# A change to a kernel

A Trainium2 kernel in Tile. Each change is traced through the code before it is run; then its result is given, and at the end why.

## The inputs

From the reference program:

~~~python
D_MODEL = 1024
BATCH = 1
SEQ = 256
DEPTH = 1
MEM_LEN = 256
D_CONV = D_MODEL
CONV_KERNEL = 31
D_SHORT = D_MODEL
SHORT_KERNEL = 3
D_POOL = D_MODEL
POOL_WINDOWS = (2, 4, 8, 16)
N_POOL_GROUPS = 4
POOL_GROUP = D_POOL // N_POOL_GROUPS
N_BRANCHES = 3
D_IN_PROJ = 2 * D_CONV + 3 * D_SHORT + D_POOL + N_BRANCHES * D_MODEL
N_XHEADS = 4
XHEAD_DIM = D_MODEL // N_XHEADS
N_EXPERTS = 32
TOP_K = 4
D_EXPERT = D_MODEL
SWIGLU_LIMIT = 7.0
SWIGLU_ALPHA = 1.702
EXPERT_BLOCK = 128
DEEPNORM_ALPHA = float((2 * DEPTH) ** 0.25)
DEEPNORM_BETA = float((8 * DEPTH) ** -0.25)
LN_EPS = 1e-5
kernel_name = "hybrid_conv_pool_xattn_moe_deepnorm"
~~~

The reference program's inputs, by name, type and shape:

~~~text
x: float32 [1, 256, 1024]
mem: float32 [1, 256, 1024]
mem_ln_g: float32 [1024]
mem_ln_b: float32 [1024]
w_in: float32 [1, 1024, 9216]
b_in: float32 [1, 9216]
conv_a_w: float32 [1, 31, 1024]
conv_a_b: float32 [1, 1024]
ln_a_g: float32 [1, 1024]
ln_a_b: float32 [1, 1024]
w_a_out: float32 [1, 1024, 1024]
b_a_out: float32 [1, 1024]
conv_b_w: float32 [1, 3, 1024]
w_b_out: float32 [1, 1024, 1024]
pool_w: float32 [1, 4, 256, 256]
pool_scale: float32 [1, 1024]
w_mix_out: float32 [1, 1024, 1024]
ln1_g: float32 [1, 1024]
ln1_b: float32 [1, 1024]
w_xq: float32 [1, 1024, 1024]
w_xk: float32 [1, 1024, 1024]
w_xv: float32 [1, 1024, 1024]
w_xo: float32 [1, 1024, 1024]
ln2_g: float32 [1, 1024]
ln2_b: float32 [1, 1024]
router_w: float32 [1, 1024, 32]
router_b: float32 [1, 32]
w_gu: float32 [1, 32, 1024, 2048]
b_gu: float32 [1, 32, 2048]
w_down: float32 [1, 32, 1024, 1024]
b_down: float32 [1, 32, 1024]
ln3_g: float32 [1, 1024]
ln3_b: float32 [1, 1024]
~~~

## The kernel

This version passes the check below. Parts that the changes do not touch are left out, as marked.

~~~python
from contextlib import ExitStack
from collections import deque
import numpy as np
import concourse.bass as bass
import concourse.tile as tile
from concourse import mybir
from concourse.bass import ds
from concourse._compat import with_exitstack
FP = mybir.dt.float32
FR = mybir.dt.float32r
BF = mybir.dt.bfloat16
I32 = mybir.dt.int32
AF = mybir.ActivationFunctionType
OP = mybir.AluOpType
AX = mybir.AxisListType.X
PSUM = bass.MemoryType.PSUM
D = 1024
T = 256
NE = 32
TAPS = 31
CAP = 64
ALPHA = float(2.0 ** 0.25)
EPS = 1e-5
LIMIT = 7.0
SWISH = 1.702
WINS = (2, 4, 8, 16)
PC = {}
_n = 0
for _name, _w in (("b_in", 72), ("conv_a", 8 * TAPS), ("conv_a_b", 8), ("ln_a_g", 8), ("ln_a_b", 8),
                  ("b_a_out", 8), ("conv_b", 24), ("pool_scale", 8), ("inv", 64), ("mem_g", 8), ("mem_b", 8),
                  ("ln2_g", 8), ("ln2_b", 8), ("router", 256), ("router_b", 32), ("b_gu", 512)):
    PC[_name] = _n
    _n += _w
NPAR = _n
NPAR1 = PC["router"]
NATIVE_IN = ()
POOL_AFTER = (3, 6)
def dense_order():
# ... lines 39 to 42 left out
    for i in range(8):
        o += [("in", 24 + i), ("in", 32 + i), ("in", 16 + i)]
        if i in POOL_AFTER:
            o.append(("pool", POOL_AFTER.index(i)))
    o += [("xv", (kp, 0)) for kp in range(4)]
    for i in range(8):
        o += [("b_out", i), ("in", 56 + i), ("in", 64 + i)]
    o += [("in", 48 + i) for i in range(8)]
    o += [("xk", i) for i in range(8)]
    o += [("a_out", i) for i in range(8)]
    o += [("mix", (kp, h)) for h in range(2) for kp in range(4)]
    o += [("xv", (kp, 1)) for kp in range(4)]
    o += [("xq", i) for i in range(8)]
    o += [("xo", (0, 0)), ("xo", (0, 1)), ("xo", (1, 0)), ("xo", (1, 1)),
          ("xo", (2, 0)), ("xo", (3, 0)), ("xo", (2, 1)), ("xo", (3, 1))]
    return o
ORDER = dense_order()
NU = len(ORDER)
NATIVE = {u for u, (k, a) in enumerate(ORDER) if k in ("xk", "xv") or (k == "in" and a in NATIVE_IN)}
RA, RE, RB = 5, 4, 12
UW = 2048
NR = RA + RE + RB
NW = NE * 12
RING_AT = tuple(range(28, 28 + 4 * 2 * RA, 4)) + tuple(range(106, 106 + 3 * 2 * RE, 3))
SLACK = 4
AHEAD = 4
ASLACK = 0
EARLY_BG = True
MEM_AT = 8
class Paced:
    def __init__(self, engine, clock, key):
        self._e, self._c, self._k = engine, clock, key
    def __getattr__(self, name):
        f = getattr(self._e, name)
        def call(*args, **kw):
            o = kw.get("out", args[0] if args else None)
            n = 1
            for x in o.shape[1:]:
                n *= x
            if self._k == "pe":
                rate = n / 2400.0
                if name == "transpose":
                    t = rate * 2
                else:
                    t = rate if args[1].dtype == FR else 4 * rate
            elif self._k == "act":
                t = 0.2 + n / 1400.0
            else:
                src = kw.get("in_", args[1] if len(args) > 1 else None)
                if name in ("bn_stats", "tensor_reduce"):
                    n = 1
                    for x in src.shape[1:]:
                        n *= x
                fast = name in ("tensor_scalar", "tensor_copy")
                t = 0.13 + n * (0.00052 if fast else 0.00104)
            self._c[self._k] += t
            return f(*args, **kw)
        return call
@with_exitstack
def trunk(ctx, tc, xT, xn, mem, wd, wm, bdn, par, rows, out, upto=None):
    nc = tc.nc
    clock = {"pe": 6.0, "dve": 4.0, "act": 4.0, "step": 0, "hold": 0}
    POOL, SP = nc.gpsimd, nc.sync
    PE, DVE, ACT = (Paced(e, clock, k) for e, k in ((nc.tensor, "pe"), (nc.vector, "dve"), (nc.scalar, "act")))
    ctx.enter_context(tc.manual_schedule())
    perm = ctx.enter_context(tc.tile_pool(name="perm", bufs=1))
    ringA = ctx.enter_context(tc.tile_pool(name="ringA", bufs=1))
    dense = ExitStack()
    early = ExitStack()
    ep = early.enter_context(tc.tile_pool(name="early", bufs=1, side="right"))
    bp = dense.enter_context(tc.tile_pool(name="big", bufs=1))
    big = {k: None for k in range(9)}
    dp = dense.enter_context(tc.tile_pool(name="dense", bufs=1))
    pp = dense.enter_context(tc.tile_pool(name="dpsum", bufs=1, space=PSUM))
    def slot(k, shape, dt, name):
        return bp.tile(shape, dt, name=name, tag=f"b{k}")
    raw, whi, wlo = {}, {}, {}
    LOOK = 2
    def load(u):
        raw[u] = dp.tile([128, D], FP, name="raw", tag="raw", bufs=3)
        SP.dma_start(out=raw[u], in_=wd[u])
    x_lo = slot(0, [128, 8, T], FR, "x_lo")
    aconv = slot(1, [128, 8, T], FP, "aconv")
    bu_hi = slot(2, [128, 8, T], FR, "bu_hi")
    K = slot(3, [128, 8, T], FP, "K")
    pool1 = slot(4, [128, 2, 4, T], FR, "pool1")
    x_hi = slot(5, [128, 8, T], FR, "x_hi")
    bu_lo = slot(6, [128, 8, T], FR, "bu_lo")
    pool0 = slot(7, [128, 2, 4, T], FR, "pool0")
    pooled = [pool0, pool1]
    memT = slot(8, [128, 8, T], FP, "memT")
    x_raw = ep.tile([128, 8, T], FP, name="x_raw", tag="x_raw")
    cprod = ep.tile([128, 8, T], FP, name="cprod")
# ... lines 136 to 141 left out
    pt = perm.tile([128, NPAR], FP, name="par")
    SP.dma_start(out=pt[:, :NPAR1], in_=par[:, :NPAR1])
    load(2)
    memn = ep.tile([128, 2, D], FP, name="memn", tag="e1")
    def mem_load():
        SP.dma_start(out=memn, in_=mem.rearrange("(c p) d -> p c d", p=128))
    def pc(name, j, n=1):
        return pt[:, PC[name] + j:PC[name] + j + n]
    jp = dp.tile([128, 128], I32, name="jp", tag="z5")
    POOL.iota(jp, pattern=[[1, 128]], base=0, channel_multiplier=-1)
    ident = perm.tile([128, 128], FP, name="ident")
    DVE.tensor_scalar(ident, jp, 0.0, None, op0=OP.is_equal)
    ones = perm.tile([128, 128], FP, name="ones")
    DVE.memset(ones, 1.0 / D)
    dummy = perm.tile([128, 1], FP, name="dummy")
    eps = perm.tile([128, 1], FP, name="eps")
    DVE.memset(eps, EPS)
    onesb = perm.tile([128, 128], BF, name="onesb")
    DVE.memset(onesb, 1.0)
    below = perm.tile([128, 128], BF, name="below")
    DVE.tensor_scalar(below, jp, 0.0, None, op0=OP.is_gt)
    slots = perm.tile([128, CAP], FP, name="slots")
    POOL.iota(slots, pattern=[[1, CAP]], base=1, channel_multiplier=0, allow_small_or_imprecise_dtypes=True)
    def split(hi, lo, src):
        ACT.activation(hi, src, AF.Copy)
        DVE.tensor_tensor(lo, src, hi, op=OP.subtract)
    pend = []
    def split_late(hi, lo, src):
        pend.append(lambda: split(hi, lo, src))
    def run_pend():
        while pend:
            pend.pop(0)()
    def split_raw(u):
        if u in NATIVE:
            return
        whi[u] = dp.tile([128, D], FR, name="whi", tag="whi", bufs=3)
        wlo[u] = dp.tile([128, D], FR, name="wlo", tag="wlo", bufs=3)
        split(whi[u], wlo[u], raw[u])
    def tmp(name, dt=FP, w=T):
        return dp.tile([128, w], dt, name=name, tag="t1", bufs=6)
    def pd(name="pd"):
        return pp.tile([128, 512], FP, name=name, tag="pd", bufs=5)
    def ptile(name="pt"):
        return pp.tile([128, 512], FP, name=name, tag="pt", bufs=3)
    def mm_ch(u, hi, lo, rw):
        p = pd()[:, :T]
        if u in NATIVE:
            w = raw[u].rearrange("p (k c) -> p k c", k=8)
            for k in range(8):
                PE.matmul(p, w[:, k, :], rw[:, k, :], start=(k == 0), stop=(k == 7))
        else:
            h = whi[u].rearrange("p (k c) -> p k c", k=8)
            l = wlo[u].rearrange("p (k c) -> p k c", k=8)
            for k in range(8):
                PE.matmul(p, h[:, k, :], hi[:, k, :], start=(k == 0), stop=False)
                PE.matmul(p, h[:, k, :], lo[:, k, :], start=False, stop=False)
                PE.matmul(p, l[:, k, :], hi[:, k, :], start=False, stop=(k == 7))
        return p
    def mm_tok(u, acc, hi, lo, rw, kp, first, last):
        for c in range(2):
            for k in range(2):
# ... lines 203 to 206 left out
                if u in NATIVE:
                    PE.matmul(acc[c], rw[:, kk, ts], raw[u][:, ws], start=s, stop=e)
                else:
                    PE.matmul(acc[c], hi[:, kk, ts], whi[u][:, ws], start=s, stop=False)
                    PE.matmul(acc[c], hi[:, kk, ts], wlo[u][:, ws], start=False, stop=False)
                    PE.matmul(acc[c], lo[:, kk, ts], whi[u][:, ws], start=False, stop=e)
    bg = deque()
    later = {}
    def run_bg(limit):
        while urgent and clock["dve"] < limit:
            urgent.popleft()()
        while clock["dve"] < limit and conv_step():
            pass
        while bg and clock["dve"] < limit and clock["step"] >= clock["hold"]:
            fn, hold = bg.popleft()
            fn()
            if hold:
                clock["hold"] = clock["step"] + hold
    def flush_bg():
        while conv_step():
            pass
        while bg:
            bg.popleft()[0]()
    def bgadd(fn, hold=0):
        bg.append((fn, hold))
    def at(key, fn):
        later.setdefault(key, []).append(fn)
    def ln_rows(pool, j, **kw):
        r = pool.tile([128, 2, D], FP, name=f"rows{j}", **kw)
        for a in range(2):
            POOL.dma_start(out=r[:, a, :], in_=rows[2 * j + a:2 * j + a + 1, :].to_broadcast([128, D]))
        return r
    def ln_tiles(n):
        st = perm.tile([128, 2, 2, 6], FP, name=f"st{n}", tag="ln_st")
        mv = perm.tile([128, 2, 2], FP, name=f"mv{n}", tag="ln_mv")
        rs = perm.tile([128, 3, 2], FP, name=f"rs{n}", tag="ln_rs")
        return st, mv, rs
    def ln_part(t, c, h, st):
        DVE.bn_stats(out=st[:, c, h, :], in_=t[:, c, h * 512:(h + 1) * 512])
    def ln_scale(c, st, mv, rs, shift):
        c0, c1 = (c, c + 1) if c is not None else (0, 2)
        for k in range(c0, c1):
            DVE.bn_aggr(out=mv[:, k, :], in_=st[:, k])
        ACT.activation(rs[:, 0, c0:c1], mv[:, c0:c1, 1], AF.Sqrt, bias=eps)
        DVE.reciprocal(rs[:, 1, c0:c1], rs[:, 0, c0:c1])
        if shift:
            DVE.scalar_tensor_tensor(rs[:, 2, c0:c1], mv[:, c0:c1, 0], -1.0, rs[:, 1, c0:c1],
                                     op0=OP.mult, op1=OP.mult)
    def ln_apply(o, t, c, mv, rs, g, b):
        DVE.scalar_tensor_tensor(t[:, c, :], t[:, c, :], mv[:, c, 0:1], g, op0=OP.subtract, op1=OP.mult)
        DVE.scalar_tensor_tensor(o[:, c, :], t[:, c, :], rs[:, 1, c:c + 1], b, op0=OP.mult, op1=OP.add)
    def ln_unit(o, t, c, mv, rs, act):
        if act:
            ACT.activation(o[:, c, :], t[:, c, :], AF.Identity, scale=rs[:, 1, c:c + 1], bias=rs[:, 2, c:c + 1])
        else:
            DVE.tensor_scalar(o[:, c, :], t[:, c, :], mv[:, c, 0:1], rs[:, 1, c:c + 1],
                              op0=OP.subtract, op1=OP.mult)
    def transposed(src, evac):
        for j in range(4):
            p = ptile("tr").rearrange("p (d t) -> p d t", d=2)
            for c in range(2):
                for d in range(2):
                    k = 2 * j + d
                    PE.transpose(p[:, d, c * 128:(c + 1) * 128], src[:, c, k * 128:(k + 1) * 128], ident)
            evac(j, p)
    def mem_norm():
        st, mv, rs = ln_tiles(0)
        for c in range(2):
            for h in range(2):
                ln_part(memn, c, h, st)
        ln_scale(None, st, mv, rs, True)
        for c in range(2):
            ln_unit(memn, memn, c, mv, rs, True)
    def mem_transpose():
        def ev(j, p):
            for d in range(2):
                k = 2 * j + d
                ACT.activation(memT[:, k, :], p[:, d, :], AF.Identity, scale=pc("mem_g", k), bias=pc("mem_b", k))
        transposed(memn, ev)
    upad = [ep.tile([128, TAPS - 1 + T], FP, name=f"u{i}") for i in range(8)]
    for i in range(8):
        POOL.memset(upad[i][:, :TAPS - 1], 0.0)
    prods = {"n": 0}
    def conv_first(i):
        for j in (i, i + 1):
            ACT.activation(aconv[:, j, :], upad[j][:, 0:T], AF.Identity, bias=pc("conv_a_b", j),
                           scale=pc("conv_a", j * TAPS))
    def conv_prod(i, k):
        n = prods["n"]
        prods["n"] += 1
        if n == 0:
            prods["buf"] = [cprod, ep.tile([128, 8, T], FP, name="cprod", tag="x_raw")]
        n %= 8
        t = prods["buf"][n // 4][:, 2 * (n % 4):2 * (n % 4) + 2, :]
        for j in range(2):
            ACT.activation(t[:, j, :], upad[i + j][:, k:k + T], AF.Identity, scale=pc("conv_a", (i + j) * TAPS + k))
        prods[i, k] = t
    def conv_tap(i, k):
        if (i, k) in prods:
            a = aconv[:, i:i + 2, :]
            DVE.tensor_tensor(a, a, prods.pop((i, k)), op=OP.add)
            return
        for j in (i, i + 1):
            a = aconv[:, j, :]
            DVE.scalar_tensor_tensor(a, upad[j][:, k:k + T], pc("conv_a", j * TAPS + k), a, op0=OP.mult, op1=OP.add)
    ready, active, plan = deque(), deque(), deque()
    def conv_pair(i):
        ready.append((i, deque(range(TAPS))))
    def conv_plan():
        while len(active) < 2 and ready:
            active.append(ready.popleft())
        if active:
# ... lines 319 to 327 left out
    def conv_step():
        while len(plan) <= AHEAD and (active or ready):
            conv_plan()
        if not plan:
            return False
        i, k = plan.popleft()
        if k:
            conv_tap(i, k)
        if k == TAPS - 1:
            conv_sum(i)
        return True
    an_hi = an_lo = None
    csum = {}
    def conv_sum(i):
        if i == 0:
            csum["s"] = perm.tile([128, T], FP, name="csum", tag="lgT")
            DVE.tensor_tensor(csum["s"], aconv[:, 0], aconv[:, 1], op=OP.add)
        else:
            for j in range(2):
                DVE.tensor_tensor(csum["s"], csum["s"], aconv[:, i + j], op=OP.add)
    def ln_a():
# ... lines 349 to 353 left out
        def red(src):
            box["p"] = ptile("mean")[:, :T]
            PE.matmul(box["p"], ones, src(), start=True, stop=True)
        def center():
            for h in range(2):
                s = slice(4 * h, 4 * h + 4)
                DVE.tensor_tensor(aconv[:, s], aconv[:, s], box["p"][:, None, :].to_broadcast([128, 4, T]),
                                  op=OP.subtract)
                ACT.activation(sq[:, s], aconv[:, s], AF.Square)
        def tree():
            DVE.tensor_tensor(sq[:, 0:2], sq[:, 0:2], sq[:, 2:4], op=OP.add)
            DVE.tensor_tensor(sq[:, 4:6], sq[:, 4:6], sq[:, 6:8], op=OP.add)
            DVE.tensor_tensor(sq[:, 0:2], sq[:, 0:2], sq[:, 4:6], op=OP.add)
            DVE.tensor_tensor(sq[:, 0], sq[:, 0], sq[:, 1], op=OP.add)
        def fin():
            std = tmp("std")
            ACT.activation(std, box["p"], AF.Sqrt, bias=eps)
            DVE.reciprocal(std, std)
            box["r"] = std
        def quarter(h):
            s = slice(2 * h, 2 * h + 2)
            DVE.tensor_tensor(aconv[:, s], aconv[:, s], box["r"][:, None, :].to_broadcast([128, 2, T]), op=OP.mult)
            for i in range(2 * h, 2 * h + 2):
                ACT.activation(sq[:, i, :], aconv[:, i, :], AF.Sigmoid, bias=pc("ln_a_b", i), scale=pc("ln_a_g", i))
                DVE.tensor_scalar(aconv[:, i, :], aconv[:, i, :], pc("ln_a_g", i), pc("ln_a_b", i),
                                  op0=OP.mult, op1=OP.add)
        def finish(h):
            s = slice(2 * h, 2 * h + 2)
            DVE.tensor_tensor(aconv[:, s], aconv[:, s], sq[:, s], op=OP.mult)
            split(an_hi[:, s], an_lo[:, s], aconv[:, s])
        bgadd(lambda: red(lambda: csum["s"]))
        bgadd(center)
        bgadd(tree, 1)
        bgadd(lambda: red(lambda: sq[:, 0]))
        bgadd(fin)
        bgadd(lambda: quarter(0))
        for h in range(1, 4):
            bgadd(lambda h=h: quarter(h))
            bgadd(lambda h=h: finish(h - 1))
        bgadd(lambda: finish(3))
    PADW = 16
    wpad = [dp.tile([128, 2, PADW + T], FP, name=f"wp{i}", tag=f"z{i}") for i in (0, 1, 2, 5)]
# ... lines 396 to 399 left out
    def flush_urgent():
        while urgent:
            urgent.popleft()()
    def pool_in(c, p):
        g, j = divmod(c, 2)
        cur = wpad[3 * (g % 2)]
        ACT.activation(cur[:, j, PADW:], p, AF.Identity, bias=pc("b_in", 40 + c))
        if j == 0:
            return
# ... lines 409 to 411 left out
        def grow(k, n):
            src, dst = box["src"], wpad[1 + n % 2]
            DVE.tensor_tensor(dst[:, :, PADW:], src[:, :, PADW:], src[:, :, PADW - k:PADW - k + T], op=OP.add)
            box["src"] = dst
        def fin():
            src = box["src"]
            pf = box["pf"] = dp.tile([128, 2, T], FP, name="pf", tag="z4")
            DVE.scalar_tensor_tensor(pf, src[:, :, PADW:], 1.0 / win, cur[:, :, PADW:], op0=OP.mult, op1=OP.subtract)
            inv = pc("inv", g * 16, win)
            DVE.tensor_tensor(pf[:, :, :win], src[:, :, PADW:PADW + win],
                              inv[:, None, :].to_broadcast([128, 2, win]), op=OP.mult)
            DVE.tensor_tensor(pf[:, :, :win], pf[:, :, :win], cur[:, :, PADW:PADW + win], op=OP.subtract)
        def out():
            l = (g % 2) * 2
            split(pooled[g // 2][:, 0, l:l + 2], pooled[g // 2][:, 1, l:l + 2], box["pf"])
        k, n = 1, 0
        while k < win:
            urgent.append(lambda k=k, n=n: grow(k, n))
            k, n = 2 * k, n + 1
        urgent.append(fin)
        urgent.append(out)
    def mm_pool(u, h):
# ... lines 434 to 436 left out
        for j in range(4):
            p = pd()[:, :T]
            for k in range(2):
                s = (j // 2) * 2 + k
                PE.matmul(p, wh[:, j, k], pooled[h][:, 0, s], start=(k == 0), stop=False)
                PE.matmul(p, wh[:, j, k], pooled[h][:, 1, s], start=False, stop=False)
                PE.matmul(p, wl[:, j, k], pooled[h][:, 0, s], start=False, stop=(k == 1))
            c = 4 * h + j
            ACT.activation(m[:, c, :], p, AF.Identity, scale=pc("pool_scale", c))
    cpt = dp.tile([128, 2, 2 + T], FP, name="cp", tag="z3")
    POOL.memset(cpt[:, :, :2], 0.0)
    hold = {}
    def ev_gate_c(i, p):
        t = tmp("gc")
        ACT.activation(t, p, AF.Identity, bias=pc("b_in", 24 + i))
        hold["gc"] = t
    def ev_v(i, p):
        cv = cpt[:, i % 2, :]
        DVE.scalar_tensor_tensor(cv[:, 2:], p, pc("b_in", 32 + i), hold["gc"], op0=OP.add, op1=OP.mult)
        t = tmp("c3")
        w = lambda k: pc("conv_b", i * 3 + k)
        ACT.activation(t, cv[:, 0:T], AF.Identity, scale=w(0))
        DVE.scalar_tensor_tensor(t, cv[:, 1:1 + T], w(1), t, op0=OP.mult, op1=OP.add)
        DVE.scalar_tensor_tensor(t, cv[:, 2:2 + T], w(2), t, op0=OP.mult, op1=OP.add)
        hold["c3"] = t
    def ev_gate_b(i, p):
        t = tmp("bu")
        DVE.scalar_tensor_tensor(t, p, pc("b_in", 16 + i), hold["c3"], op0=OP.add, op1=OP.mult)
        split_late(bu_hi[:, i, :], bu_lo[:, i, :], t)
    state = {}
    def ev_q(i, p):
        h, j = divmod(i, 2)
        if j == 0:
            state["q", h] = dp.tile([128, 2, T], FP, name="q", tag=f"z{h % 2}")
        ACT.activation(state["q", h][:, j, :], p, AF.Copy, scale=1.0 / 16.0)
    def scores(h):
        q = state["q", h]
        sp = ptile("sc").rearrange("p (c m) -> p c m", c=2)
        for c in range(2):
            for kd in range(2):
                PE.matmul(sp[:, c, :], q[:, kd, c * 128:(c + 1) * 128], K[:, 2 * h + kd, :],
                          start=(kd == 0), stop=(kd == 1))
        mx = dp.tile([128, 4], FP, name="mx", tag="mx", bufs=2)
        DVE.tensor_reduce(out=mx[:, 0:2], in_=sp, axis=AX, op=OP.max, negate=True)
        pr = dp.tile([128, 2, T], FP, name="pr", tag=f"z{2 + h % 2}")
        for c in range(2):
            ACT.activation(pr[:, c, :], sp[:, c, :], AF.Exp, bias=mx[:, c:c + 1], accum_out=mx[:, 2 + c:3 + c])
        DVE.reciprocal(mx[:, 2:4], mx[:, 2:4])
        for c in range(2):
            DVE.tensor_scalar(pr[:, c, :], pr[:, c, :], mx[:, 2 + c:3 + c], None, op0=OP.mult)
        state["pr", h] = pr
    def prob_t(h):
        p = ptile("prT").rearrange("p (m t) -> p m t", m=2)
        for mc in range(2):
            for c in range(2):
                PE.transpose(p[:, mc, c * 128:(c + 1) * 128], state["pr", h][:, c, mc * 128:(mc + 1) * 128], ident)
        t = dp.tile([128, 2, T], FP, name="prTs", tag=f"z{4 + h % 2}")
        ACT.activation(t, p, AF.Copy)
        state["prT", h] = t
    def pv(h):
        t = state["prT", h]
        p = ptile("pv").rearrange("p (d t) -> p d t", d=2)
        for d in range(2):
            c0 = h * 256 + d * 128
            for mc in range(2):
                PE.matmul(p[:, d, :], state["V"][:, mc, c0:c0 + 128], t[:, mc, :], start=(mc == 0), stop=(mc == 1))
        split(state["o_hi"][:, 2 * h:2 * h + 2, :], state["o_lo"][:, 2 * h:2 * h + 2, :], p)
# ... lines 504 to 506 left out
    def router_fold():
        wb = tmp("wb").rearrange("p (k e) -> p k e", k=8)
        sh3 = [128, 8, NE]
        sw = tmp("sw")[:, :2 * NE].rearrange("p (a e) -> p a e", a=2)
        DVE.tensor_tensor(wb, rw, pc("ln2_b", 0, 8)[:, :, None].to_broadcast(sh3), op=OP.mult)
        DVE.tensor_tensor(rw, rw, pc("ln2_g", 0, 8)[:, :, None].to_broadcast(sh3), op=OP.mult)
        for a, src in enumerate((rw, wb)):
            DVE.tensor_reduce(out=sw[:, a, :], in_=src.rearrange("p k e -> p e k"), axis=AX, op=OP.add)
        state["sw"] = sw
    def router_sums():
        p = ptile("sw")[:, :2 * NE].rearrange("p (a e) -> p a e", a=2)
        PE.matmul(p, ones, state["sw"], start=True, stop=True)
        DVE.tensor_scalar(swg[:, 0, :], p[:, 0, :], float(D), None, op0=OP.mult)
        DVE.scalar_tensor_tensor(swg[:, 1, :], p[:, 1, :], float(D), pc("router_b", 0, NE), op0=OP.mult, op1=OP.add)
    def router_half(h):
        x1 = state["x1"]
        if h == 0:
            state["lp"] = ptile("lgT")
        rT = {}
        for j in (2 * h, 2 * h + 1):
            p = pd("tr").rearrange("p (d t) -> p d t", d=2)
            for d in range(2):
                for c in range(2):
                    k = 2 * j + d
                    PE.transpose(p[:, d, c * 128:(c + 1) * 128], x1[:, c, k * 128:(k + 1) * 128], ident)
            rT[j] = dp.tile([128, 2, T], FP, name="rT", tag=f"z{j}")
            ACT.activation(rT[j][:, 0], p[:, 0], AF.Copy)
            if h == 1:
                ln_part(x1, j - 2, 1, state["ln"][0])
            DVE.tensor_copy(out=rT[j][:, 1], in_=p[:, 1])
        for k in range(4 * h, 4 * h + 4):
            PE.matmul(state["lp"][:NE, :T], rw[:, k, :], rT[k // 2][:, k % 2], start=(k == 0), stop=(k == 7))
    def residual(base, acc, h, c):
        s = slice(h * 512, (h + 1) * 512)
        DVE.scalar_tensor_tensor(base[:, c, s], base[:, c, s], ALPHA, acc[c], op0=OP.mult, op1=OP.add)
    ring = {}
    pools = {"ra": ringA}
    def ring_place(n):
        k = n % NR
        p, k = ("ra", k) if k < RA else ("re", k - RA) if k < RA + RE else ("rb", k - RA - RE)
        return pools[p], f"{p}{k}"
    def ring_load(n, pool, tag, parts=1):
        ring[n] = pool.tile([128, UW], FP, name="ring", tag=tag)
        w = UW // parts
        return [lambda i=i: SP.dma_start(out=ring[n][:, i * w:(i + 1) * w], in_=wm[n, :, i * w:(i + 1) * w])
                for i in range(parts)]
    def sigm(p, arg, o):
        ACT.activation(o, p, AF.Sigmoid, bias=pc("b_in", arg))
        return o
    def evac(u, kind, arg, p):
        if kind == "in":
            if arg < 8:
                state["pa"] = p
            elif arg < 16:
                i = arg - 8
                sg = sigm(p, arg, tmp("sg"))
                DVE.scalar_tensor_tensor(upad[i][:, TAPS - 1:], state["pa"], pc("b_in", i), sg,
                                         op0=OP.add, op1=OP.mult)
                if i % 2 == 1:
                    conv_pair(i - 1)
                    if i == 7:
                        ln_a()
            elif arg < 24:
                ev_gate_b(arg - 16, p)
            elif arg < 32:
                ev_gate_c(arg - 24, p)
            elif arg < 40:
                ev_v(arg - 32, p)
            elif arg < 48:
                pool_in(arg - 40, p)
            elif arg < 56:
                sigm(p, arg, state["sa"][:, arg - 48, :])
            elif arg < 64:
                sg = sigm(p, arg, tmp("sb"))
                DVE.tensor_tensor(sg, state["yb"], sg, op=OP.mult)
                state["t"] = sg
            else:
                i = arg - 64
                sg = sigm(p, arg, tmp("sc"))
                DVE.tensor_tensor(m[:, i, :], m[:, i, :], sg, op=OP.mult)
                DVE.tensor_tensor(m[:, i, :], m[:, i, :], state["t"], op=OP.add)
        elif kind == "xk":
            ACT.activation(K[:, arg, :], p, AF.Copy)
        elif kind == "b_out":
            state["yb"] = p
        elif kind == "a_out":
            t = tmp("ya")
            DVE.scalar_tensor_tensor(t, p, pc("b_a_out", arg), state["sa"][:, arg, :], op0=OP.add, op1=OP.mult)
            DVE.tensor_tensor(m[:, arg, :], m[:, arg, :], t, op=OP.add)
            split_late(state["m_hi"][:, arg, :], state["m_lo"][:, arg, :], m[:, arg, :])
        elif kind == "xq":
            ev_q(arg, p)
    operand = {"in": lambda: (x_hi, x_lo, x_raw), "xk": lambda: (None, None, memT),
               "b_out": lambda: (bu_hi, bu_lo, None), "a_out": lambda: (an_hi, an_lo, None),
               "xq": lambda: (state["x1_hi"], state["x1_lo"], None)}
    def step(u):
        kind, arg = ORDER[u]
        clock["step"] = u
        if u + LOOK + 1 < NU:
            load(u + LOOK + 1)
        if u + LOOK < NU:
            split_raw(u + LOOK)
        run_pend()
# ... lines 610 to 616 left out
        elif kind == "pool":
            mm_pool(u, arg)
        else:
            kp, h = arg
            if kp == 0:
                state["acc", h] = [pd("acc") for _ in range(2)]
            acc = state["acc", h]
            if kind == "xv":
                if arg == (0, 0):
                    state["V"] = slot(4, [128, 2, D], FP, "V")
                mm_tok(u, acc, None, None, memT, kp, kp == 0, kp == 3)
                if kp == 3:
                    for c in range(2):
                        ACT.activation(state["V"][:, c, h * 512:(h + 1) * 512], acc[c], AF.Copy)
            else:
                hi, lo = (state["m_hi"], state["m_lo"]) if kind == "mix" else (state["o_hi"], state["o_lo"])
                mm_tok(u, acc, hi, lo, None, kp, kp == 0, kp == 3)
                if kp == 3:
                    if h == 0:
                        state["ln"] = ln_tiles(1 if kind == "mix" else 2)
                    for c in range(2):
                        residual(state["x1"], acc, h, c)
                    if kind == "mix" or h == 0:
                        for c in range(2):
                            ln_part(state["x1"], c, h, state["ln"][0])
        clock["dve"] = max(clock["dve"], clock["pe"] - 3.0)
        clock["act"] = max(clock["act"], clock["pe"] - 3.0)
        for f in later.pop(("post", u), []):
            f()
        run_bg(clock["pe"] + SLACK)
    first = {ka: u for u, ka in enumerate(ORDER)}
    at(("post", MEM_AT), mem_load)
    at(("post", MEM_AT + 4), mem_norm)
    at(("post", MEM_AT + 7), mem_transpose)
    for h in range(4):
        u = first["xq", 2 * h + 1]
        at(("post", u + 1), lambda h=h: scores(h))
        at(("post", u + 3), lambda h=h: prob_t(h))
        at(("post", u + 4), lambda h=h: pv(h))
    def ln1_tail():
        x1, (st, mv, rs), r = state["x1"], state["ln"], state["rows1"]
        ln_scale(None, st, mv, rs, False)
        for c in range(2):
            ln_apply(x1, x1, c, mv, rs, r[:, 0, :], r[:, 1, :])
    def ln1_transpose():
        hi = slot(1, [128, 8, T], FR, "x1_hi")
        lo = slot(2, [128, 8, T], FR, "x1_lo")
        state["x1_hi"], state["x1_lo"] = hi, lo
        transposed(state["x1"], lambda j, p: split(hi[:, 2 * j:2 * j + 2, :], lo[:, 2 * j:2 * j + 2, :], p))
    at(("post", first["mix", (3, 1)]), ln1_tail)
    at(("post", first["mix", (1, 0)]), router_fold)
    at(("post", first["mix", (3, 0)]), router_sums)
    at(("post", first["xo", (2, 1)]), lambda: router_half(0))
    def rows2_scale():
        ACT.activation(state["rows2"], state["rows2"], AF.Copy, scale=ALPHA)
    at(("post", first["xq", 6]), rows2_scale)
    def preload(func):
        ACT.activation(dummy, eps, func)
    at(("post", first["xo", (3, 0)]), lambda: preload(AF.Sqrt))
    at(("post", first["xq", 0] - 1), ln1_transpose)
    for i, s in enumerate(pieces):
        split(x_hi[:, s], x_lo[:, s], x_raw[:, s])
        if i == 0:
            split_raw(0)
    split_raw(1)
    for u in range(NU):
        kind, arg = ORDER[u]
        if u in RING_AT:
            n, i = divmod(RING_AT.index(u), 2)
            if i == 0:
                halves = ring_load(n, *ring_place(n), 2)
            halves[i]()
        if u == 12:
            SP.dma_start(out=pt[:, NPAR1:], in_=par[:, NPAR1:])
        if (kind, arg) == ("pool", 0):
            m = ep.tile([128, 8, T], FP, name="m", tag="e1")
        if (kind, arg) == ("in", 48):
            state["sa"] = slot(7, [128, 8, T], FP, "sa")
        if (kind, arg) == ("a_out", 0):
            flush_bg()
            state["m_hi"] = slot(2, [128, 8, T], FR, "m_hi")
            state["m_lo"] = slot(6, [128, 8, T], FR, "m_lo")
        if (kind, arg) == ("mix", (0, 0)):
            early.close()
            pools["re"] = ctx.enter_context(tc.tile_pool(name="ringE", bufs=1, side="right", reuse_waits="tile"))
            state["x1"] = slot(7, [128, 2, D], FP, "x1")
            POOL.dma_start(out=state["x1"], in_=xn.rearrange("(c p) d -> p c d", p=128))
            state["rows1"] = ln_rows(bp, 0, tag="b0")
        if (kind, arg) == ("xq", 0):
            state["rows2"] = ln_rows(bp, 1, tag="b8")
            state["o_hi"] = slot(5, [128, 8, T], FR, "o_hi")
            state["o_lo"] = slot(6, [128, 8, T], FR, "o_lo")
        step(u)
    x1, (st, mv, rs) = state["x1"], state["ln"]
    router_half(1)
    for c in range(2):
        DVE.bn_aggr(out=mv[:, c, :], in_=st[:, c])
    lgT = perm.tile([NE, T], FP, name="lgT", tag="lgT")
    ACT.activation(rs[:, 0, :], mv[:, :, 1], AF.Sqrt, bias=eps)
    ACT.activation(lgT, state["lp"][:NE, :T], AF.Copy)
    r2 = state["rows2"]
    dense.close()
    pools["rb"] = ctx.enter_context(tc.tile_pool(name="ringB", bufs=1, reuse_waits="tile"))
    mw = ctx.enter_context(tc.tile_pool(name="moew", bufs=1, reuse_waits="tile"))
    mq = ctx.enter_context(tc.tile_pool(name="mpsum", bufs=1, space=PSUM, reuse_waits="tile"))
    def fetch(n, now=True):
        if n < NW and n not in ring:
            todo = ring_load(n, *ring_place(n), 2 if n == NW - 1 else 1)
            if not now:
                return todo
            for f in todo:
                f()
        return []
    first_loads = [fetch(n, False) for n in range(RA + RE, NR)]
    for n in [*range(8), *range(9, RB), 8]:
        for f in first_loads[n]:
            f()
    yn = mw.tile([128, 2, D], FP, name="yn", tag="yn")
    DVE.reciprocal(rs[:, 1, :], rs[:, 0, :])
    DVE.scalar_tensor_tensor(rs[:, 2, :], mv[:, :, 0], -1.0, rs[:, 1, :], op0=OP.mult, op1=OP.mult)
    lbase = spare[:, 1]
    for c in range(2):
        DVE.scalar_tensor_tensor(lbase[:, c, :], swg[:, 0, :], rs[:, 2, c:c + 1], swg[:, 1, :], op0=OP.mult, op1=OP.add)
    for c in range(2):
        ln_unit(yn, x1, c, mv, rs, True)
    def misc(name="mi"):
        return mq.tile([128, 512], FP, name=name, tag="mi")
    acc = [[mq.tile([128, 512], FP, name=f"acc{c}{h}") for h in range(2)] for c in range(2)]
    lq = misc("lg")
    for c in range(2):
        PE.transpose(lq[:, c * NE:(c + 1) * NE], lgT[:, c * 128:(c + 1) * 128], ident[:NE, :NE])
    sh = [128, 2, NE]
    def rt(name, dt=FP, shape=None):
        return mw.tile(shape or sh, dt, name=name)
    PADE = 16
    rtmp = mw.tile([128, 512], FP, name="rtmp", tag="act")
    w = 2 * (PADE + NE)
    eqp = [rtmp[:, i * w:(i + 1) * w].rearrange("p (c e) -> p c e", c=2) for i in range(3)]
# ... lines 755 to 758 left out
    for c in range(2):
        DVE.scalar_tensor_tensor(lg[:, c, :], lq[:, c * NE:(c + 1) * NE], rs[:, 1, c:c + 1], lbase[:, c, :],
                                 op0=OP.mult, op1=OP.add)
    m8 = rt("m8", shape=[128, 2, 8])
    for c in range(2):
        DVE.max(out=m8[:, c, :], in_=lg[:, c, :])
    v4 = m8[:, :, 3:4].to_broadcast(sh)
    eq = eqp[0][:, :, PADE:]
    DVE.tensor_tensor(eq, lg, v4, op=OP.is_equal)
    DVE.tensor_tensor(gt, lg, v4, op=OP.is_gt)
    ngm = rt("ngm", shape=[128, 2])
    left = rt("left", shape=[128, 2])
    between = [lambda: DVE.tensor_scalar(ngm, m8[:, :, 0], -1.0, None, op0=OP.mult),
               lambda: DVE.tensor_reduce(out=left, in_=gt, axis=AX, op=OP.add),
               lambda: None,
               lambda: DVE.tensor_scalar(left, left, -1.0, 4.0, op0=OP.mult, op1=OP.add), lambda: None]
    src, k, n = eqp[0], 1, 0
    while k < NE:
# ... lines 777 to 781 left out
    for c in range(2):
        ACT.activation(ex[:, c, :], lg[:, c, :], AF.Exp, bias=ngm[:, c:c + 1])
    preload(AF.Sigmoid)
    DVE.tensor_tensor(sel, src[:, :, PADE:], left[:, :, None].to_broadcast(sh), op=OP.is_le)
    DVE.tensor_tensor(sel, sel, eq, op=OP.mult)
    selb = rt("selb", BF)
    DVE.tensor_tensor(selb, sel, gt, op=OP.add)
    pq = misc("pos")
    PE.matmul(pq[:, 0:NE], below, selb[:, 0, :], start=True, stop=True)
    PE.matmul(pq[:, NE:2 * NE], onesb, selb[:, 0, :], start=True, stop=False)
    PE.matmul(pq[:, NE:2 * NE], below, selb[:, 1, :], start=False, stop=True)
    PE.matmul(pq[:, 2 * NE:3 * NE], onesb, selb[:, 0, :], start=True, stop=False)
    PE.matmul(pq[:, 2 * NE:3 * NE], onesb, selb[:, 1, :], start=False, stop=True)
    posm = rt("posm")
    DVE.scalar_tensor_tensor(posm, pq[:, :2 * NE].rearrange("p (c e) -> p c e", c=2), 1.0, selb,
# ... lines 797 to 800 left out
    def finish_routing():
        DVE.tensor_copy(out=cmx, in_=pq[0:1, 2 * NE:3 * NE])
        DVE.tensor_tensor(ex, ex, selb, op=OP.mult)
        DVE.tensor_reduce(out=left, in_=ex, axis=AX, op=OP.add)
        DVE.reciprocal(left, left)
        DVE.tensor_tensor(gates, ex, left[:, :, None].to_broadcast(sh), op=OP.mult)
        DVE.tensor_copy(out=cnt[:, :NE], in_=cmx)
        DVE.tensor_reduce(out=cmx[:, 0:1], in_=cmx, axis=AX, op=OP.max)
        DVE.tensor_copy(out=cnt[:, NE:], in_=cmx[:, 0:1])
    def hpt():
        return mq.tile([128, 512], FP, name="hp", tag="hp", bufs=2)
    def ypt():
        return mq.tile([128, 512], FP, name="yp", tag="yp")
    def onehot(g):
        s4 = [128, 2, 2, CAP]
        G = mw.tile(s4, FP, name="G", tag="G")
        DVE.tensor_tensor(G, posm[:, :, 2 * g:2 * g + 2][:, :, :, None].to_broadcast(s4),
                          slots[:, None, None, :].to_broadcast(s4), op=OP.is_equal)
        xg = mw.tile([128, 8, 2 * CAP], FP, name="xg", tag="xg", bufs=2)
        return xg, G
    def gather(xg, G, p, k0, n):
        p = p.rearrange("p (d t) -> p d t", d=4)
        for k in range(k0, k0 + n):
            for c in range(2):
                PE.matmul(p[:, k % 4, :], yn[:, c, k * 128:(k + 1) * 128], G[:, c].rearrange("p a b -> p (a b)"),
                          start=(c == 0), stop=(c == 1))
        for k in range(k0, k0 + n):
            if k % 2 == 0:
                ACT.activation(xg[:, k, :], p[:, k % 4, :], AF.Identity, scale=pc("ln2_g", k), bias=pc("ln2_b", k))
            else:
                DVE.tensor_scalar(xg[:, k, :], p[:, k % 4, :], pc("ln2_g", k), pc("ln2_b", k),
                                  op0=OP.mult, op1=OP.add)
    def spread(g, G):
        s4 = [128, 2, 2, CAP]
        Gg = mw.tile(s4, FP, name="Gg", tag="sg")
        DVE.tensor_tensor(Gg, G, gates[:, :, 2 * g:2 * g + 2][:, :, :, None].to_broadcast(s4), op=OP.mult)
        p = misc("gtp")[:, :T].rearrange("p (c t) -> p c t", c=2)
        for c in range(2):
            PE.transpose(p[:, c, :], Gg[:, c].rearrange("p a b -> p (a b)"), ident)
        GT = mw.tile([128, 2, 128], FP, name="GT", tag="GT")
        ACT.activation(GT, p, AF.Copy)
        return GT
    def up_part(hp, xs, w, ks):
        wv = w.rearrange("p (k h c) -> p k h c", h=2, c=512)
        for i, kk in enumerate(ks):
            for h in range(2):
                PE.matmul(hp[64 * h:64 * h + 64, :], xs(kk), wv[:, i, h, :], start=(kk == 0), stop=(kk == 7))
    def act_half(hs, bias, act, b):
        hT = misc("hT").rearrange("p (q h t) -> p q h t", q=4, h=2)
        for q in range(4):
            PE.transpose(hT[:, q].rearrange("p a b -> p (a b)"), hs[:, q * 128:(q + 1) * 128], ident)
        hb = mw.tile([128, 4, 2, CAP], FP, name="hb", tag="hb")
        DVE.tensor_tensor(hb, hT, bias.rearrange("p (q h) -> p q h", h=2)[:, :, :, None]
                          .to_broadcast([128, 4, 2, CAP]), op=OP.add)
        sg = mw.tile([128, 4, CAP], FP, name="sg", tag="sg")
        DVE.tensor_scalar(hb[:, :, 0, :], hb[:, :, 0, :], LIMIT, None, op0=OP.min)
        ACT.activation(sg, hb[:, :, 0, :], AF.Sigmoid, scale=SWISH)
        DVE.tensor_scalar(hb[:, :, 1, :], hb[:, :, 1, :], LIMIT, -LIMIT, op0=OP.min, op1=OP.max)
        DVE.scalar_tensor_tensor(hb[:, :, 1, :], hb[:, :, 1, :], 1.0, hb[:, :, 0, :], op0=OP.add, op1=OP.mult)
        DVE.tensor_tensor(act[:, 4 * b:4 * b + 4, :], hb[:, :, 1, :], sg, op=OP.mult)
    def down(yp, act, w, fs):
        wv = w.rearrange("p (k h c) -> p k h c", h=2, c=512)
        for i, f in enumerate(fs):
            for h in range(2):
                PE.matmul(yp[64 * h:64 * h + 64, :], act[:, f, :], wv[:, i, h, :], start=(f == 0), stop=(f == 7))
    def evac_h(hp):
        hs = mw.tile([128, 512], FP, name="hs", tag="hs")
        ACT.activation(hs, hp, AF.Copy)
        return hs
    def evac_y(ys, yp, po):
        ACT.activation(ys[po:po + 64, 0:512], yp[0:64, :], AF.Copy)
        DVE.tensor_copy(out=ys[po:po + 64, 512:1024], in_=yp[64:128, :])
    def new_ys(name="ys"):
        return mw.tile([128, D], FP, name=name, tag="ys")
    def scatter(GTp, ys, rows_):
        for c in range(2):
            for h in range(2):
                PE.matmul(acc[c][h], GTp[:rows_, c, :], ys[:rows_, h * 512:(h + 1) * 512], start=False, stop=False)
    groups = {0: onehot(0)}
    finish_routing()
    bd = mw.tile([NE, D], FP, name="bd", tag="ys")
    POOL.dma_start(out=bd, in_=bdn)
    yf = mw.tile([128, D], FP, name="yf", tag="xg", bufs=2)
    yf = [[yf[:, :512], yf[:, 512:]], [mw.tile([128, 512], FP, name="yf", tag=t) for t in ("hb", "hs")]]
# ... lines 885 to 889 left out
    def acc_residual(c):
        for h in range(2):
            PE.matmul(acc[c][h], ident, yf[c][h], start=True, stop=False)
    def acc_bias():
        gp = misc("gT")
        for c in range(2):
            PE.transpose(gp[:NE, c * 128:(c + 1) * 128], gates[:, c, :], ident)
        gT = perm.tile([NE, T], FP, name="gT", tag="lgT")
        ACT.activation(gT, gp[:NE, :T], AF.Copy)
        for c in range(2):
            for h in range(2):
                PE.matmul(acc[c][h], gT[:, c * 128:(c + 1) * 128], bd[:, h * 512:(h + 1) * 512],
                          start=False, stop=False)
    def overflow():
        kw = dict(min_val=0, max_val=T, skip_runtime_bounds_check_because="a count of tokens")
        top = nc.values_load(cnt[0:1, NE:NE + 1], **kw)
        wv = wm.rearrange("(e u) p c -> e u p c", u=12)
        bg = pt[:, PC["b_gu"]:PC["b_gu"] + 512].rearrange("p (e n) -> p e n", e=NE)
        with tc.If(top > CAP):
            with tc.For_i(0, NE, 1) as e:
                ce = nc.values_load(cnt[0:1, ds(e, 1)], **kw)
                for j in range(1, T // CAP):
                    with tc.If(ce > CAP * j):
                        over_block(e, j, wv, bg)
    def over_block(e, j, wv, bg):
        col = mw.tile([128, 20], FP, name="col", tag="col")
        DVE.tensor_scalar(col[:, 0:2], posm[:, :, ds(e, 1)].rearrange("p c e -> p (c e)"), float(-CAP * j), None,
                          op0=OP.add)
        DVE.tensor_copy(out=col[:, 2:4], in_=gates[:, :, ds(e, 1)].rearrange("p c e -> p (c e)"))
        DVE.tensor_copy(out=col[:, 4:20], in_=bg[:, ds(e, 1), :].rearrange("p e n -> p (e n)"))
        G = mw.tile([128, 2, CAP], FP, name="Go", tag="Go")
# ... lines 921 to 923 left out
        xo = mw.tile([128, 512], FP, name="xgo", tag="hb")
# ... lines 925 to 931 left out
        act = mw.tile([128, 8, CAP], FP, name="act", tag="act")
        def piece(u, k):
            w = new_ys("wo")
            SP.dma_start(out=w, in_=wv[ds(e, 1), u, :, k * 1024:(k + 1) * 1024].rearrange("e p c -> (e p) c"))
            return w
# ... lines 937 to 945 left out
        Gg = mw.tile(s3, FP, name="Ggo", tag="sg")
# ... lines 947 to 950 left out
        GT = mw.tile([CAP, 2, 128], FP, name="GTo", tag="hs")
# ... lines 952 to 957 left out
    for e in range(NE):
# ... lines 959 to 967 left out
        act = mw.tile([128, 8, CAP], FP, name="act", tag="act")
        hp0, hp1 = hpt(), hpt()
        def up(hp, b, q):
            n = n0 + 4 * b + q
            up_part(hp, xs, ring[n], (2 * q, 2 * q + 1))
            fetch(n + NR)
        def dn(q):
            n = n0 + 8 + q
            down(yp, act, ring[n], (2 * q, 2 * q + 1))
            fetch(n + NR)
# ... lines 978 to 1007 left out
        if i == 0:
            GT = spread(g, G)
# ... lines 1010 to 1013 left out
        if e == NE - 1:
            GTlo = mw.tile([64, 2, 128], FP, name="GTlo", tag="Go")
            DVE.tensor_copy(out=GTlo, in_=GT[64:128])
            r3 = mw.tile([128, 2, D], FP, name="rows3", tag="yn")
# ... lines 1018 to 1024 left out
        if e == NE - 1:
            yl_ys = mw.tile([128, 512], FP, name="yl_ys", tag="hs")
# ... lines 1027 to 1034 left out
    st, mv, rs = ln_tiles(3)
    o3 = [mw.tile([128, D], FP, name="o3", tag="xg", bufs=2) for _ in range(2)]
# ... lines 1037 to 1056 left out
def col_units(w):
    n = w.shape[1] // 128
    return np.asarray(w).reshape(8, 128, n, 128).transpose(2, 1, 0, 3).reshape(n, 128, 1024)
def row_units(w):
    return {(kp, h): np.ascontiguousarray(
        w[kp * 256:(kp + 1) * 256, h * 512:(h + 1) * 512].reshape(2, 128, 512).transpose(1, 0, 2)).reshape(128, 1024)
        for kp in range(4) for h in range(2)}
def pack(i):
    f = {k: np.asarray(v) for k, v in i.items()}
    x, mem = f["x"][0], f["mem"][0]
# ... lines 1067 to 1081 left out
    def col(v, n):
        return np.asarray(v).reshape(n, 128).T
    def chw(w, taps):
        return w.reshape(taps, 8, 128).transpose(2, 1, 0).reshape(128, 8 * taps)
# ... lines 1086 to 1100 left out
def kernel(**inputs):
# ... lines 1102 to 1105 left out
    for name, a in pack(inputs):
        a = np.ascontiguousarray(a)
        arrays[f"in_{name}"] = a
        args.append(nc.dram_tensor(f"in_{name}", a.shape, mybir.dt.from_np(a.dtype), kind="ExternalInput").ap())
    args.append(nc.dram_tensor("out_0", (T, D), FP, kind="ExternalOutput").ap())
# ... lines 1111 to 1115 left out
~~~

## The check

Each version is built for the chip and then run in the instruction-level simulator with its race detector on. The run must end, and the outputs must be finite and agree with the reference within bounds. A version can fail by a data race, a semaphore race, a deadlock, NaN or inf, wrong values, a read of memory that it has not written, or a refusal by the build. The simulator fills memory that was never written with NaN and refuses most reads of bytes that still belong to an earlier tile. Tile gives a tile its slot at its first write; tiles of one tag take their slots in the order in which the code first writes them, while other ready work may be reordered; a deadlock over slots is found when the kernel is built.

## Change 1, to the kernel above

~~~diff
--- before.py
+++ after.py
@@ -62,6 +62,10 @@
 RA, RE, RB = 5, 4, 12
 UW = 2048
 NR = RA + RE + RB
+BIG = tuple(f"b{i}" for i in range(9))
+RB_TAGS = BIG[:7] + ("rb0", "rb1", "rb2") + BIG[7:]
+RB_AT = (NU - 13, NU - 12) + tuple(range(NU - 7, NU))
+RB_AT = RB_AT[:len(RB_AT) // 2 * 2]
 NW = NE * 12
 RING_AT = tuple(range(28, 28 + 4 * 2 * RA, 4)) + tuple(range(106, 106 + 3 * 2 * RE, 3))
 SLACK = 4
@@ -110,7 +114,7 @@
     dense = ExitStack()
     early = ExitStack()
     ep = early.enter_context(tc.tile_pool(name="early", bufs=1, side="right"))
-    bp = dense.enter_context(tc.tile_pool(name="big", bufs=1))
+    bp = ctx.enter_context(tc.tile_pool(name="big", bufs=1, reuse_waits="tile"))
     big = {k: None for k in range(9)}
     dp = dense.enter_context(tc.tile_pool(name="dense", bufs=1))
     pp = dense.enter_context(tc.tile_pool(name="dpsum", bufs=1, space=PSUM))
@@ -269,20 +273,38 @@
                     k = 2 * j + d
                     PE.transpose(p[:, d, c * 128:(c + 1) * 128], src[:, c, k * 128:(k + 1) * 128], ident)
             evac(j, p)
-    def mem_norm():
-        st, mv, rs = ln_tiles(0)
-        for c in range(2):
+    def mem_norm(u):
+        st, mv, rs = mem_ln = [perm.tile([128] + list(x.shape[1:]), FP, name=f"mem{i}")
+                               for i, x in enumerate(ln_tiles(0))]
+        def stats(c):
             for h in range(2):
                 ln_part(memn, c, h, st)
-        ln_scale(None, st, mv, rs, True)
+            DVE.bn_aggr(out=mv[:, c, :], in_=st[:, c])
+        def root():
+            ACT.activation(rs[:, 0, :], mv[:, :, 1], AF.Sqrt, bias=eps)
+        def scale():
+            DVE.reciprocal(rs[:, 1, :], rs[:, 0, :])
+            DVE.scalar_tensor_tensor(rs[:, 2, :], mv[:, :, 0], -1.0, rs[:, 1, :], op0=OP.mult, op1=OP.mult)
+        def turn(j):
+            p = ptile("tr").rearrange("p (d t) -> p d t", d=2)
+            for c in range(2):
+                for d in range(2):
+                    k = 2 * j + d
+                    PE.transpose(p[:, d, c * 128:(c + 1) * 128], memn[:, c, k * 128:(k + 1) * 128], ident)
+            def ev():
+                for d in range(2):
+                    k = 2 * j + d
+                    ACT.activation(memT[:, k, :], p[:, d, :], AF.Identity, scale=pc("mem_g", k), bias=pc("mem_b", k))
+            at(("post", u + 12 + j), ev)
+        at(("post", u), mem_load)
+        at(("post", u + 4), lambda: stats(0))
+        at(("post", u + 5), lambda: stats(1))
+        at(("post", u + 7), root)
+        at(("post", u + 8), scale)
         for c in range(2):
-            ln_unit(memn, memn, c, mv, rs, True)
-    def mem_transpose():
-        def ev(j, p):
-            for d in range(2):
-                k = 2 * j + d
-                ACT.activation(memT[:, k, :], p[:, d, :], AF.Identity, scale=pc("mem_g", k), bias=pc("mem_b", k))
-        transposed(memn, ev)
+            at(("post", u + 9 + c), lambda c=c: ln_unit(memn, memn, c, mv, rs, True))
+        for j in range(4):
+            at(("post", u + 11 + j), lambda j=j: turn(j))
     upad = [ep.tile([128, TAPS - 1 + T], FP, name=f"u{i}") for i in range(8)]
     for i in range(8):
         POOL.memset(upad[i][:, :TAPS - 1], 0.0)
@@ -540,11 +562,15 @@
         s = slice(h * 512, (h + 1) * 512)
         DVE.scalar_tensor_tensor(base[:, c, s], base[:, c, s], ALPHA, acc[c], op0=OP.mult, op1=OP.add)
     ring = {}
-    pools = {"ra": ringA}
+    pools = {}
     def ring_place(n):
         k = n % NR
-        p, k = ("ra", k) if k < RA else ("re", k - RA) if k < RA + RE else ("rb", k - RA - RE)
-        return pools[p], f"{p}{k}"
+        if k < RA:
+            return ringA, f"ra{k}"
+        if k < RA + RE:
+            return pools["re"], f"re{k - RA}"
+        tag = RB_TAGS[k - RA - RE]
+        return (bp if tag in BIG else pools["rb"]), tag
     def ring_load(n, pool, tag, parts=1):
         ring[n] = pool.tile([128, UW], FP, name="ring", tag=tag)
         w = UW // parts
@@ -645,9 +671,7 @@
             f()
         run_bg(clock["pe"] + SLACK)
     first = {ka: u for u, ka in enumerate(ORDER)}
-    at(("post", MEM_AT), mem_load)
-    at(("post", MEM_AT + 4), mem_norm)
-    at(("post", MEM_AT + 7), mem_transpose)
+    mem_norm(MEM_AT)
     for h in range(4):
         u = first["xq", 2 * h + 1]
         at(("post", u + 1), lambda h=h: scores(h))
@@ -685,6 +709,11 @@
             n, i = divmod(RING_AT.index(u), 2)
             if i == 0:
                 halves = ring_load(n, *ring_place(n), 2)
+            halves[i]()
+        if u in RB_AT:
+            n, i = divmod(RB_AT.index(u), 2)
+            if i == 0:
+                halves = ring_load(RA + RE + n, *ring_place(RA + RE + n), 2)
             halves[i]()
         if u == 12:
             SP.dma_start(out=pt[:, NPAR1:], in_=par[:, NPAR1:])
@@ -727,10 +756,8 @@
             for f in todo:
                 f()
         return []
-    first_loads = [fetch(n, False) for n in range(RA + RE, NR)]
-    for n in [*range(8), *range(9, RB), 8]:
-        for f in first_loads[n]:
-            f()
+    for n in range(RA + RE, NR):
+        fetch(n)
     yn = mw.tile([128, 2, D], FP, name="yn", tag="yn")
     DVE.reciprocal(rs[:, 1, :], rs[:, 0, :])
     DVE.scalar_tensor_tensor(rs[:, 2, :], mv[:, :, 0], -1.0, rs[:, 1, :], op0=OP.mult, op1=OP.mult)
~~~

### Trace

1. Hunks in order.
   - Constants: `BIG`, `RB_TAGS` (b0..b6, rb0..rb2, b7, b8) and `RB_AT`, cut to an even length.
   - `bp` moves from `dense` to `ctx`, with `reuse_waits="tile"`.
   - `mem_norm(u)` becomes staged callbacks with perm tiles mem0..mem2; `mem_transpose` becomes `turn(j)`/`ev`.
   - `ring_place` returns `ringA`, `re`, `bp` or `rb`.
   - The three `at` calls become `mem_norm(MEM_AT)`.
   - The main loop gains an `RB_AT` block using `halves`.
   - After `dense.close()`, `fetch(n)` runs for n = 9..20 instead of the reordered list.

2. NU has to be fixed, since `RB_AT` depends on it. Lines 39 to 42 of `dense_order` are left out. The printed part appends 24+2+4+24+8+8+8+8+4+8+8 = 106 units. Among these the "in" columns are 16..39, 48..55 and 56..71. D_IN_PROJ/128 = 72 and `evac` handles columns 0..15 and 40..47, which the printed lines never append. Each is needed once, so 24 more give NU = 130. As a cross-check, mix (0,0) is then unit 102, where `pools["re"]` is made, and `RING_AT` first needs it at 106.

3. `RB_AT` is (117, 118, 123..129), nine entries, cut to 117, 118, 123, 124, 125, 126, 127, 128. That is four tiles: n = 9, 10, 11, 12 on tags b0, b1, b2, b3.

4. Are the old tiles on those tags finished by then? The b0 tile is `rows1`, last read in `ln1_tail` after unit 109. b1 and b2 hold `x1_hi`/`x1_lo`, last read by xq 7 at unit 121. b3 holds K, last read by `scores(3)`, posted at first["xq",7]+1 = 122. The new tiles start at 117, 123, 125 and 127. Each tile is 2048*4 = 8192 B, as is each b slot (8*256*4). Order and size both hold.

5. Can those loads block SP? The load at 123 waits for PE at unit 121, whose raw data was requested three units ahead. No cycle appears.

6. After `dense.close()`, b7 holds `x1` and b8 holds `rows2`, both with readers later in the code, such as `ln_unit(yn, x1, c, mv, rs, True)`. A tile's release depends on all its accessors, so the loads of n = 19 and 20 wait on SP. These are the last two loads of that list, and the printed readers need no later SP load. `bd` comes over the POOL queue. Lines 885 to 889, which may read `r2`, are left out.

7. `mem_norm` with u = 8: load at 8, stats at 12 and 13, root 15, scale 16, `ln_unit` at 17 and 18, `turn` at 19..22, `ev` at 20..23. `ev` is registered for a later key while its `turn` runs, so `later.pop` still finds it. At 20 the list is turn(1), ev(0): two "pt" tiles of three bufs. memT is complete at 23, before xv (0,0) at about 50. The formulas equal those of `ln_scale` with shift. The unused `ln_tiles(0)` tiles are never written and so take no slot.

8. Space grows by about 160 B in perm (96, 32, 32 after padding). From the visible dense-phase tiles: perm 8320, ringA 40960, big 73728, dense 55904, early 33792, together 212704 B against about 208 KiB. This visible sum fits by only about 100 B. `spare`, `swg` and `sq` are in left-out lines, so the sum stays incomplete. Afterwards 9 b slots plus 3 rb slots equal the former 12 rb slots.

9. Does the `RB_AT` block share state with the `RING_AT` block? Both assign `halves`, and each calls `halves[i]()` on a later trip. `RING_AT` from its tenth entry is range(106, 130, 3): 106, 109 (n=5), 112, 115 (n=6), 118, 121 (n=7), 124, 127 (n=8). The two sequences interleave, so the trips are run by hand.
   - u=115: RING i=1, second half of ring[6]. Correct.
   - u=117: RB n=0, i=0; `halves` = ring[9]'s pair; first half of ring[9] is loaded.
   - u=118: RING n=7, i=0; `halves` = ring[7]'s pair, first half loaded. Then RB has index 1, i=1: no new assignment, and `halves[i]()` runs ring[7]'s second half.
   - u=121: RING i=1, ring[7]'s second half again.
   - u=123: RB n=1, i=0; first half of ring[10].
   - u=124: RING n=8 replaces `halves`, loads the first half of ring[8]; RB i=1 then loads ring[8]'s second half.
   - u=125, 126: ring[11] first and second halves.
   - u=127: RING i=1 uses ring[11]'s pair (second half repeated); RB n=3, i=0 loads the first half of ring[12].
   - u=128: second half of ring[12].

10. So the second halves of ring[9] and ring[10], columns 1024..2047, are never requested here. Does the later list close this? `fetch` acts only if `n not in ring`, and `ring_load` has already set ring[9] and ring[10]. No load follows. The lambdas bind `ring[n]` with the n of their own `ring_load` call, so the swapped calls really do write ring[7] and ring[8].

11. Who reads these columns? n0 is set in left-out lines, but the use `n = n0 + 8 + q` and 12 units per expert give n0 = 0 for the first expert, so ring[9] is `dn(1)`: `down(yp, act, ring[n], (2, 3))`. With `wv` as (k h c), h=2, c=512, i=1 covers columns 1024..2047. The matmul for f=3 thus reads bytes 4096..8191 of slot b0, last written as `rows1`; the ring tile never wrote them. ring[10] does the same in b1 with `x1_hi`'s bytes.

12. Weighing: the repeated half loads write the same data before use and only cost time. The tight space is unproven either way. The missing halves of ring[9] and ring[10] are fixed by Python control flow and so occur on every schedule. The simulator is expected to refuse the first expert's down matmul at f=3, since those bytes still belong to an earlier tile. The forecast is a read of stale, unwritten tile memory.

Verdict before the run: it reads memory that it has not written, or goes out of bounds (chance of passing: 3 in 100).

### Result

The version read memory that it had not written, or went out of bounds.

~~~text
RuntimeError: Attempt to read data for sbuf tensor ring_4177 (id: 463) accessed memory that's potentially conflicting with
  - rows0_3815 (line 239, id: 409)
~~~

## Trying a fix

Steps 9 to 11 found it: `ring_4177` (id 463) fits `ring[9]` on b0, whose second half was never loaded. `rows0_3815` (line 239, id 409) is b0's earlier tile, made by `ln_rows(bp, 0, tag="b0")`. The `RB_AT` block needs its own list; renaming there also mends `ring[10]`.

~~~diff
--- before.py
+++ after.py
@@ -714,6 +714,6 @@
             n, i = divmod(RB_AT.index(u), 2)
             if i == 0:
-                halves = ring_load(RA + RE + n, *ring_place(RA + RE + n), 2)
-            halves[i]()
+                rb_halves = ring_load(RA + RE + n, *ring_place(RA + RE + n), 2)
+            rb_halves[i]()
         if u == 12:
             SP.dma_start(out=pt[:, NPAR1:], in_=par[:, NPAR1:])
~~~

With separate lists, units 118 and 124 load the second halves of `ring[9]` and `ring[10]`, while `ring[7]` and `ring[8]` get each half once. All eight `RB_AT` entries form whole pairs. No tile or byte is added, so space is unchanged. The b0 to b3 readers precede their loads in program order. What remains is a fault beyond the first expert, such as a later wait on b7 or b8, which the early stop could have hidden; that seems unlikely. Chance of passing: 91 in 100.

The patched version passed the check.

The run confirms that the renamed list cures the fault. By the code, with step 2's 130 units, each half of `ring[7]` to `ring[12]` is now requested once, and no further fault appeared in the check. It does not test `ring[10]` alone, and the patched version was not run on a chip. The early stop could not have hidden a deadlock over b7 or b8, as the try supposed: such a deadlock is found when the kernel is built, and the first version had been built. The patch adds no ordering and gives up no part of the change. The two blocks still reuse `n` and `i`, but each sets them before use.

## Why change 1 failed

The check states the rule that decides the case: the simulator refuses most reads of bytes that still belong to an earlier tile. Before the change only the `RING_AT` block kept a pair of loads in `halves` between trips, so nothing could replace it in between. On a chip (not run) no check would stop the read: the down matmul would take layer-norm row values as weights and give wrong output.

The trace in hindsight. The forecast before the run was right. Step 9's hand run of both schedules decided it, with step 10 closing the `fetch` escape and step 11 placing the read. Recounted and confirmed: 130 units with the 24 that step 2 inferred, `RB_AT` with eight entries, bytes 4096..8191 for the unloaded half, and the space sum of 212704 B.

One slip: step 9's "from its tenth entry is range(106, 130, 3)" is false; range(28, 68, 4) has ten entries, so 106 is the eleventh. The indices n=5 to 8 used there are right.

Step 2 inferred 24 units from left-out lines, and step 11 inferred n0 = 0. The conflict with rows0 fits both, though the message names no reader and so does not prove n0 = 0. The build got through, so step 8's open space sum fits. The pass of the patched version bears out steps 5 and 6, which saw no deadlock in the new loads.

To carry over. When a change adds a second two-part load schedule beside an existing one, merge both lists of trip numbers by hand and check that no variable held between the two parts is replaced in between. Check also whether a later "already loaded" test hides the missing part.
